# A change to a kernel

A Trainium2 kernel in raw Bass. Each change is traced through the code before it is run; then its result is given, and at the end why.

## The inputs

From the reference program:

~~~python
D_MODEL = 1024
BATCH = 1
SEQ = 1024
DEPTH = 1
DEC_BATCH = 1
DEC_SEQ = 64
PAST_LEN = 2048
CHUNK = 64
HEAD_DIM = 64
N_HEADS_A = 8
N_IDX_HEADS = 8
IDX_DIM = 64
TOPK_MAX = 256
N_HEADS_B = 8
N_KV_B = 2
GROUP_B = N_HEADS_B // N_KV_B
WINDOW = 128
WINDOW_CHUNKS = WINDOW // CHUNK
NUM_BUCKETS = 32
MAX_DISTANCE = 1024
D_FF = 4 * D_MODEL
EPS = 1e-6
Q_BLOCK = 128
NEG_INF = -1e30
WIDTH_A = N_HEADS_A * HEAD_DIM
WIDTH_B = N_HEADS_B * HEAD_DIM
SPLITS = (WIDTH_A, HEAD_DIM, HEAD_DIM, N_IDX_HEADS * IDX_DIM, IDX_DIM, N_IDX_HEADS,
          WIDTH_B, N_KV_B * HEAD_DIM, N_KV_B * HEAD_DIM, D_MODEL, D_MODEL)
IN_COLS = sum(SPLITS)
kernel_name = 'hybrid_stream_dsa_swa_step'
_drawn_inputs = setup_inputs
def setup_inputs(seed: int = 0) -> dict:
    key = jax.random.key(seed)
    ks = jax.random.split(key, 24)
    f32 = jnp.float32
    def nrm(k, shape, s):
        return jax.random.normal(k, shape, f32) * s
    w_c = min(WINDOW, PAST_LEN)
    return {
        'x_prompt': nrm(ks[0], (BATCH, SEQ, D_MODEL), 1.0),
        'x_sample': nrm(ks[1], (DEC_BATCH, DEC_SEQ, D_MODEL), 1.0),
        'cache_k_a': nrm(ks[2], (DEPTH, DEC_BATCH, PAST_LEN, HEAD_DIM), 1.0),
        'cache_v_a': nrm(ks[3], (DEPTH, DEC_BATCH, PAST_LEN, HEAD_DIM), 1.0),
        'cache_kidx': nrm(ks[4], (DEPTH, DEC_BATCH, PAST_LEN, IDX_DIM), 1.0),
        'cache_k_win': nrm(ks[5], (DEPTH, DEC_BATCH, w_c, N_KV_B, HEAD_DIM), 1.0),
        'cache_v_win': nrm(ks[6], (DEPTH, DEC_BATCH, w_c, N_KV_B, HEAD_DIM), 1.0),
        'c_prompt': nrm(ks[7], (BATCH, D_MODEL), 1.0),
        'c_sample': nrm(ks[8], (DEC_BATCH, D_MODEL), 1.0),
        'w_ada': nrm(ks[9], (DEPTH, D_MODEL, 6 * D_MODEL), 0.5 * D_MODEL ** -0.5),
        'b_ada': nrm(ks[10], (DEPTH, 6 * D_MODEL), 0.02),
        'g_norm1': 1.0 + nrm(ks[11], (DEPTH, D_MODEL), 0.05),
        'w_in': nrm(ks[12], (DEPTH, D_MODEL, IN_COLS), D_MODEL ** -0.5),
        'w_oa': nrm(ks[13], (DEPTH, WIDTH_A, D_MODEL), WIDTH_A ** -0.5),
        'w_ob': nrm(ks[14], (DEPTH, WIDTH_B, D_MODEL), WIDTH_B ** -0.5),
        'w_out': nrm(ks[15], (DEPTH, D_MODEL, D_MODEL), D_MODEL ** -0.5),
        'sinks': nrm(ks[16], (DEPTH, N_HEADS_B), 1.0),
        'rel_table': nrm(ks[17], (NUM_BUCKETS, N_HEADS_A + N_HEADS_B), 0.5),
        'g_norm2': 1.0 + nrm(ks[18], (DEPTH, D_MODEL), 0.05),
        'w_up': nrm(ks[19], (DEPTH, D_MODEL, D_FF), D_MODEL ** -0.5),
        'w_down': nrm(ks[20], (DEPTH, D_FF, D_MODEL), D_FF ** -0.5),
        'g_final': 1.0 + nrm(ks[21], (D_MODEL,), 0.05),
    }
def setup_inputs(seed=0):
    import zlib
    import numpy as np
    out = dict(_drawn_inputs(seed))
    spreads = {}
    factors = {'cache_k_a': 3.769,
     'cache_v_a': 3.176,
     'cache_kidx': 3.468,
     'sinks': 22.651,
     'rel_table': 4.677}
    for name, (base, spread) in spreads.items():
        noise = np.random.default_rng([zlib.crc32(name.encode()), seed]).standard_normal(out[name].shape)
        drawn = base * np.exp(spread * noise) if base else spread * noise
        out[name] = jnp.asarray(drawn.astype(out[name].dtype))
    for name, factor in factors.items():
        out[name] = (out[name] * factor).astype(out[name].dtype)
    return out
~~~

## The kernel

This version passes the check below. Parts that the changes do not touch are left out, as marked.

~~~python
from contextlib import ExitStack, contextmanager
import concourse.bass as bass
from concourse import mybir
F32 = mybir.dt.float32
F32R = mybir.dt.float32r
I32 = mybir.dt.int32
ALU = mybir.AluOpType
ACT = mybir.ActivationFunctionType
AX = mybir.AxisListType.X
P = 128
DM = 1024
SEQ = 1024
# ... lines 13 to 30 left out
ACTW = KT * TOK
# ... lines 32 to 75 left out
def attention_units():
    units = []
    for br in "ab":
        for pair in range(4):
            heads = [2 * pair, 2 * pair + 1]
            if br == "a":
# ... lines 82 to 85 left out
            for lanes, i in plan:
                w = P * (i + 1) if br == "a" else (P if i == 0 else 2 * P)
                units.append(dict(br=br, pair=pair, heads=lanes, lanes=len(lanes), blk=i, w=w))
            units.append(dict(br=br, pair=pair, heads=heads, lanes=1, blk=None, w=SKEYS if br == "a" else 3 * CHUNK))
    piece = group = 0
    weighs = [0, 0]
    for n, u in enumerate(units + [None] * 4):
        if u:
            u["n"] = n
            u["pieces"] = []
            for c0 in range(0, u["w"], 1024):
                u["pieces"].append((piece, c0, min(1024, u["w"] - c0)))
                piece += 1
            tiles = [(lane, kb) for lane in range(u["lanes"]) for kb in range(-(-u["w"] // P))]
            u["groups"] = []
            for k0 in range(0, len(tiles), 4):
                u["groups"].append((group, weighs[group % 2], tiles[k0:k0 + 4]))
                weighs[group % 2] += 1
                group += 1
        for m, last in enumerate(units[k] if 0 <= k < len(units) else None for k in (n - 2, n - 3, n - 4)):
# ... lines 106 to 108 left out
    return units
def hybrid_step(nc, x_prompt, x_sample, cache_k_a, cache_v_a, cache_kidx, cache_k_win, cache_v_win,
# ... lines 111 to 114 left out
    with ExitStack() as ctx:
        ARENA, ARENA_AT = 53200, 16512
        ctx.enter_context(nc.sbuf_tensor("arena", [P, ARENA], F32))
        def at(name, shape, dt, off):
            size = 1
            for s in shape[1:]:
                size *= s
            assert off + size <= ARENA, name
            return nc.alloc_sbuf_tensor_at(name, shape, dt, offset=ARENA_AT + 4 * off)
        A, B, C = 0, 2 * ACTW, 4 * ACTW
# ... lines 125 to 130 left out
        def keep(name, shape, dt=F32):
            size = 1
            for s in shape[1:]:
                size *= s
            t = at(name, shape, dt, small[0])
            small[0] += -(-size // 8) * 8
            return t
        ident = keep("ident", [P, P])
        swap = keep("swap", [P, P])
        swap_r = keep("swap_r", [P, P], F32R)
        diag_r = keep("diag_r", [P, P], F32R)
        z_out_at = small[0]
        z_out = keep("z_out", [P, 2, TOK])
        modT = keep("modT", [P, 48, 2])
        gain1 = keep("gain1", [P, KT, 2])
        gain2 = keep("gain2", [P, KT, 2])
        vecT = keep("vecT", [P, 80])
        sig_c = keep("sig_c", [P, 16])
        siluT = keep("siluT", [P, 16])
        w_tok = keep("w_tok", [P, NT, 8])
        row_sq = keep("row_sq", [P, NT])
        row_rstd = keep("row_rstd", [P, NT])
        key_bits = keep("key_bits", [P, NSEL], I32)
        bit = keep("bit", [P, 1], I32)
        cand = keep("cand", [P, NSEL], I32)
        flip = keep("flip", [P, NSEL], I32)
        thresh = keep("thresh", [P, NSEL], I32)
        count = keep("count", [P, NSEL])
        accept = keep("accept", [P, NSEL], I32)
        need = keep("need", [P, NSEL])
        key_low = keep("key_low", [P, NSEL], I32)
# ... lines 162 to 173 stand in the diff
        nsink_pair = keep("nsink_pair", [P, 4])
        ada_w = [at(f"ada_w{s}", [P, KT, 512], F32, B + 4096 * s) for s in range(2)]
        xT_out = [at(f"xT_out{s}", [P, KT, P], F32, B + 10240 + 1024 * s) for s in range(2)]
        h_f = [at(f"h_f{s}", [P, KT, P], F32, B + (12288, 14480)[s]) for s in range(2)]
        x_sq = at("x_sq", [P, DM], F32, B + 13312)
        vec_rows = at("vec_rows", [80, P], F32, B + 14336)
        table_sb = at("table_sb", [NBUCKETS, 16], F32, B + 14464)
        onehot = at("onehot", [NBUCKETS, RELS], F32, B + 14480)
        bias_rows = at("bias_rows", [16, RELS], F32, A)
        mod_rows = at("mod_rows", [2, 6 * DM], F32, C)
        x_tok = [at(f"x_tok{s}", [P, DM], F32, x_at) for s, x_at in
                 enumerate((C + 6144, C + 7168, B + 8192, B + 9216, z_out_at, z_out_at + 1024))]
        h_hi = at("h_hi", [P, KT, TOK], F32R, A)
        h_lo = at("h_lo", [P, KT, TOK], F32R, A + ACTW)
# ... lines 188 to 204 left out
        count_dump = at("count_dump", [P, SEL_W], F32, B)
        sign_dump = [at(f"sign_dump{s}", [P, SKEYS], F32, B + 12480 - s * SKEYS) for s in range(2)]
        kA_hi = at("kA_hi", [P, TOK], F32R, A)
        kA_lo = at("kA_lo", [P, TOK], F32R, A + 1088)
        kv_tok = at("kv_tok", [P, NT, P], F32, A + 2176)
        vb_tok = at("vb_tok", [P, NT, P], F32, A + 3328)
        cacheV = at("cacheV", [P, 16, HD], F32, A + 4480)
        biasA = [at(f"biasA{s}", [P, SEQ], F32, A + 5504 + 1024 * s) for s in range(2)]
        q_raw = at("q_raw", [P, TOK], F32, A + 7552)
        q_hl = [at(f"q_hl{s}", [P, TOK], F32R, (A + 8640, A + 9728, W + 3264, W + 4352, A + 4480, A + 5568)[s])
# ... lines 215 to 220 stand in the diff
        y_tok = [at(f"y_tok{s}", [P, NT, P], F32, (A + 16192, W + 2112, A + 1152)[s]) for s in range(3)]
        y_hi = [at(f"y{b}_hi", [P, 4, TOK], F32R, B + ACTW * n) for n, b in enumerate("AB")]
        y_lo = [at(f"y{b}_lo", [P, 4, TOK], F32R, B + ACTW * n + 4352) for n, b in enumerate("AB")]
        kAS_hi = at("kAS_hi", [P, PAST], F32R, B + ACTW)
        kAS_lo = at("kAS_lo", [P, PAST], F32R, B + ACTW + 2048)
        biasS = at("biasS", [P, SKEYS], F32, B + ACTW + 4096)
        tok_raw = [at(f"tok_raw{m}", [P, TOK], F32, (B + 7424, A + 8640, A + 9728, A + 10816)[m]) for m in range(4)]
        kA_raw = at("kA_raw", [P, TOK], F32, B + 6336)
        cacheA = at("cacheA", [P, 16, 2, HD], F32, B + 14912)
        kidx_tok = at("kidx_tok", [P, NT, P], F32, B + 3136)
# ... lines 231 to 236 left out
        biasBS = at("biasBS", [P, 4, 3 * CHUNK], F32, A)
        vwin = at("vwin", [P, P], F32, A + 768)
        kwin_d = at("kwin_d", [P, 2, 2, HD], F32, A + 896)
        kB_raw = at("kB_raw", [P, 2, TOK], F32, A + 4480)
        m_hi = at("m_hi", [P, KT, TOK], F32R, A)
        m_lo = at("m_lo", [P, KT, TOK], F32R, A + ACTW)
# ... lines 243 to 251 left out
        rstd_b = at("rstd_b", [P, TOK], F32, A + 3264)
        h2_n = at("h2_n", [P, 2, TOK], F32, A + 4352)
        h2_f = at("h2_f", [P, 2, TOK], F32, A + 6528)
        ones = at("ones", [P, P], F32, A + 8704)
        u_hi = at("u_hi", [P, 4, TOK], F32R, A)
        u_lo = at("u_lo", [P, 4, TOK], F32R, A + 4352)
        u_relu = at("u_relu", [P, 2, 368], F32, A + 8832)
        u_sq = at("u_sq", [P, 2, 368], F32, A + 9568)
        g_fin = at("g_fin", [P, DM], F32, A + 11016)
        y_sq = [at(f"y_sq{s}", [P, DM], F32, A + (12040, 15144)[s]) for s in range(2)]
        y_out = [at(f"y_out{s}", [P, DM], F32, A + 13064 + 1024 * s) for s in range(2)]
        fin_sq = at("fin_sq", [P, NT], F32, A + 15112)
        fin_rstd = at("fin_rstd", [P, NT], F32, A + 15128)
        psum = ctx.enter_context(nc.psum_tensor("psum", [P, 8, 512], F32))
        psum_w = psum[:, :, :].rearrange("p b c -> p (b c)")
        def bank(b, n=512, rows=slice(0, P)):
            return psum_w[rows, 512 * b:512 * b + n]
        zT = nc.dram_tensor("zT_scratch", (NTILE * P, TOK), F32, kind="Internal")
        xTd = nc.dram_tensor("xT_scratch", (DM, TOK), F32, kind="Internal")
        relF = nc.dram_tensor("rel_bias_scratch", (16, RELS), F32, kind="Internal")
        names = {}
        def sem(name):
            if name not in names:
                names[name] = ctx.enter_context(nc.semaphore(name))
            return names[name]
        block = ctx.enter_context(nc.Block())
        units = attention_units()
        NU = len(units)
        starts = [u["n"] + 1 for u in units if u["blk"] is None]
# ... lines 281 to 293 stand in the diff
            blk = min(n, P)
            return ap.rearrange("p (b c) -> p b c", c=blk)[:, :, ::-1]
        def blocks(ap, n):
            return ap.rearrange("p (b c) -> p b c", c=min(n, P))
        def pair_slot(pair):
            return 0 if pair % 2 == 0 else (1 if pair < 4 else 2)
        def q_slot(hh):
            return 2 * pair_slot(hh // 2) + hh % 2
        def through(n):
            return units[n - 1]["pieces"][-1][0] + 1
# ... lines 304 to 309 left out
        def sel_cols(n):
            if n < NSEL - 1:
                return slice(SEL_OFF[SEL_BLOCKS[n]], SEL_OFF[SEL_BLOCKS[n]] + P * (SEL_BLOCKS[n] + 1)), slice(0, P)
            return slice(SEL_SAMPLE, SEL_SAMPLE + SKEYS), slice(0, DEC)
        @block.sync
        def _(sp):
            jobs = Count()
            raw_in = sem("raw_in0"), sem("raw_in1")
            def twice(dst, make_src, signal):
                for half in range(2):
                    sp.dma_start(dst(slice(64 * half, 64 * half + 64)), make_src(half)).then_inc(signal, 16)
# ... lines 321 to 384 left out
            twice(lambda r: kI_raw[r, :], lambda half: bass.AP(zT, T_KI * P * TOK, [[TOK, HD], [1, TOK]]), sem("kI_in"))
            for half in range(2):
                sp.dma_start(cacheI[:, :, half, :], cache_kidx[0, 0].rearrange("(t p) d -> p t d", p=P))\
# ... lines 388 to 394 left out
            for n, b in enumerate(SEL_BLOCKS + [NBLK]):
# ... lines 396 to 398 left out
                twice(lambda r: qI_raw[r, :, 0:w],
                      lambda half: bass.AP(zT, T_QI * P * TOK + b * P, [[TOK, HD], [HD * TOK, 8], [1, w]]), sem("qI_in"))
# ... lines 401 to 406 left out
            twice(lambda r: kA_raw[r, :], lambda half: bass.AP(zT, T_KV * P * TOK, [[TOK, HD], [1, TOK]]), sem("kA_in"))
            for half in range(2):
                sp.dma_start(cacheA[:, :, half, :], cache_k_a[0, 0].rearrange("(t p) d -> p t d", p=P))\
# ... lines 410 to 418 left out
            def load_q(hh):
# ... lines 420 to 422 left out
                twice(lambda r: q_raw[r, :], lambda half: bass.AP(zT, row * TOK, [[TOK, HD], [1, TOK]]), sem("q_in"))
            def load_bias(pair):
                for half in range(2):
                    hh = 2 * pair + half
                    if pair:
                        sp.wait_ge(sem("biased"), starts[pair - 1] + (8, 12)[half])
                    sp.dma_start(biasA[half][:, :], bass.AP(relF, hh * RELS + REL0 - (SEQ - P) - (P - 1), [[1, P], [1, SEQ]]))\
                        .then_inc(sem(f"biasA_in{half}"), 16)
                if pair:
                    sp.wait_ge(sem("biased"), starts[pair])
                twice(lambda r: biasS[r, :],
                      lambda half: bass.AP(relF, (2 * pair + half) * RELS + REL0 - PAST - (DEC - 1), [[1, DEC], [1, SKEYS]]),
# ... lines 435 to 456 left out
            sp.wait_ge(sem("y_done"), NA)
            for half in range(2):
                r = slice(64 * half, 64 * half + 64)
                sp.dma_start(kwin_d[:, :, half, :], cache_k_win[0, 0]).then_inc(sem("kwin_in"), 16)
                sp.dma_start(kB_raw[r, :, :], bass.AP(zT, T_KB * P * TOK, [[TOK, HD], [HD * TOK, 2], [1, TOK]]))\
                    .then_inc(sem("kB_in"), 16)
                sp.dma_start(biasBS[r, :, :], bass.AP(relF, (8 + half) * RELS + REL0 - P - (DEC - 1),
# ... lines 464 to 476 left out
            for g, _ in units[NA - 1]["turn"]:
# ... lines 478 to 514 left out
        def _(pl):
# ... lines 516 to 554 left out
            for hh in range(16):
# ... lines 556 to 560 left out
                if hh % 2 == 1:
                    pair = hh // 2
                    if pair >= 2:
                        pl.wait_ge(sem("piece_made"), through(starts[pair - 1]))
                    for half in range(2):
                        pl.tensor_copy(q_pair[pair_slot(pair)][:, 64 * half:64 * half + 64],
                                       q_hl[q_slot(hh - 1 + half)][:, 0:DEC].bitcast(F32)).then_inc(sem("q_pair_done"), 1)
# ... lines 568 to 572 left out
        def _(pe):
# ... lines 574 to 590 left out
            def project(trips, after=None):
                with loop(pe, trips, dict(per)) as i:
                    for u in range(2):
                        start_job()
                        for g, (c0, n) in enumerate(GROUPS):
                            group_product(u, KT, range(KT), slice(0, P), h_hi, h_lo, range(KT), c0, n, 3 * u + g, first=(g == 0))
# ... lines 597 to 602 left out
            for m in range(5):
                ins = pe.matmul(bank(m, n_rel, slice(0, 16)), table_sb[:, :], onehot[:, n_rel * m:n_rel * (m + 1)],
# ... lines 605 to 610 left out
            def ada(n, in_count, slot):
                pe.wait_ge(sem(f"ada_in{slot}"), in_count)
                pe.wait_ge(sem("ada_out"), n)
                for k in range(KT):
                    ins = pe.matmul(bank(6 + slot, 512, slice(0, 2)), siluT[:, k::KT], ada_w[slot][:, k, :],
# ... lines 616 to 715 left out
            for m in range(4):
# ... lines 717 to 720 left out
                for t in range(NT):
                    n = P if t < NBLK else DEC
                    ins = pe.transpose(bank(b0, 1152, slice(0, n))[:, t * P:t * P + P], tok_raw[m][:, t * P:t * P + n], ident[:, :])
                ins.then_inc(sem("tok_turned"), 1)
            for name, v in (("tok_done", 4), ("kA_lo_done", 1), ("kAS_lo_done", 2), ("mask_ready", 1), ("cacheV_in", 16)):
                pe.wait_ge(sem(name), v)
            def logits(u):
                pair = u["pair"] + 4 * (u["br"] == "b")
                if u["blk"] is None:
                    pe.wait_ge(sem("q_pair_done"), 2 * (pair + 1))
                    queries = [q_pair[pair_slot(pair)][:, :]]
                else:
                    q0 = TOK - P - P * u["blk"]
                    hh = [8 * (u["br"] == "b") + h for h in u["heads"]]
                    pe.wait_ge(sem("q_split"), hh[-1] + 1)
# ... lines 736 to 744 stand in the diff
                                 for cc in range(0, w, 512)]
                    elif u["br"] == "a":
                        for cc in range(0, w, 512):
                            n, k0 = min(512, w - cc), c0 + cc
                            parts.append((cc, n, kAS_hi[:, k0:k0 + n], kAS_lo[:, k0:k0 + n]) if k0 < PAST
                                         else (cc, n, kA_hi[:, SEQ:TOK], kA_lo[:, SEQ:TOK]))
                    elif u["blk"] is not None:
                        k0 = max(0, u["blk"] - 1) * P
                        parts = [(0, w, kB_hi[:, g, k0:k0 + w], kB_lo[:, g, k0:k0 + w])]
                    else:
                        parts = [(0, P, kBS_hi[:, g, :], kBS_lo[:, g, :]),
# ... lines 756 to 762 stand in the diff
                            pe.matmul(out, q, khi, start=True, stop=False)
                            ins = pe.matmul(out, q, klo, start=False, stop=not (masked or diag))
                            if masked:
                                m0 = (SEL_SAMPLE if u["blk"] is None else SEL_OFF[u["blk"]]) + c0 + cc
                                ins = pe.matmul(out, swap_r[:, :], selmask[:, m0:m0 + n], start=False, stop=True)
                            if diag:
                                ins = pe.matmul(psum_w[:, out0 + w - P:out0 + w], swap_r[:, :], diag_r[:, :],
                                                start=False, stop=True)
                    ins.then_inc(sem("piece_made"), 1)
            def values(u, kb):
                own = u["w"] - P * kb < P
                if u["br"] == "a":
                    tok = kv_tok[:, kb if u["blk"] is not None else NBLK, HD:P]
                    return tok[0:DEC] if own else (tok if u["blk"] is not None else cacheV[:, kb, :])
                g = u["pair"] // 2
                c = slice(g * HD, g * HD + HD)
                if u["blk"] is not None:
                    return vb_tok[:, max(0, u["blk"] - 1) + kb, c]
                return vb_tok[0:DEC, NBLK, c] if own else vwin[:, c]
            def turn_probs(u, g, tiles):
                s, k = g % 2, g // 2
# ... lines 784 to 790 stand in the diff
                s, k = g % 2, g // 2
                pe.wait_ge(sem(f"turn_read{s}"), k + 1)
                last = -(-u["w"] // P) - 1
                for m, (lane, kb) in enumerate(tiles):
                    n = min(P, u["w"] - P * kb)
                    ins = pe.matmul(bank(6 + u["n"] % 2)[:, HD * lane:HD * lane + HD], probT[s][0:n, m * P:m * P + P],
                                    values(u, kb), start=(kb == 0), stop=(kb == last))
                ins.then_inc(sem(f"probT_used{s}"), 1)
            def turn_outputs(pair, part):
                pe.wait_ge(sem("y_done"), starts[pair + 1])
                for g, tl in units[starts[pair + 1] - 1]["turn"][part:part + 1]:
# ... lines 802 to 807 left out
            def weigh_all(u):
                groups = u["groups"]
                if u["n"] >= 2:
                    pe.wait_ge(sem("y_done"), u["n"] - 1)
                for k, (g, before, tiles) in enumerate(groups):
                    weigh(u, g, before, tiles)
                    if k + 2 < len(groups):
                        turn_probs(u, groups[k + 2][0], groups[k + 2][2])
            logits(units[0])
            logits(units[1])
            for u in units:
                n = u["n"]
# ... lines 820 to 829 stand in the diff
                    turn_outputs(pair, part)
                if n + 1 == NA:
                    pe.wait_ge(sem("kwin_in"), 32)
                    pe.wait_ge(sem("piece_biased"), through(NA))
                    for g in range(2):
                        ins = pe.transpose(bank(0)[:, g * P:g * P + P], kwin_d[:, g, :, :].rearrange("p a d -> p (a d)"), ident[:, :])
                    ins.then_inc(sem("kwin_turned"), 1)
                    pe.wait_ge(sem("kB_lo_done"), 2)
# ... lines 838 to 843 stand in the diff
            for g, _ in units[NU - 1]["turn"]:
                pe.wait_ge(sem(f"turn_read{g % 2}"), g // 2 + 1)
            per_mix = {jobs: 2, uses: 12}
            with loop(pe, 4, per_mix):
                for u in range(2):
                    start_job()
                    for g, (c0, n) in enumerate(GROUPS):
                        for br in range(2):
                            group_product(u, KT, range(4 * br, 4 * br + 4), slice(0, P), y_hi[br], y_lo[br], range(4),
                                          c0, n, 2 * g + br, first=(g == 0 and br == 0))
            with loop(pe, 4, dict(per)):
                for u in range(2):
                    start_job()
                    for g, (c0, n) in enumerate(GROUPS):
                        if u == 0:
                            pe.wait_ge(sem("mixed"), 6 + 22 + g)
                        group_product(u, KT, range(KT), slice(0, P), m_hi, m_lo, range(KT), c0, n, 3 * u + g, first=(g == 0))
# ... lines 861 to 868 left out
            with loop(pe, 8, {jobs: 8, uses: 36, u_made: 12}):
                for d in range(4):
                    start_job()
                    for g, (c0, n) in enumerate(GROUPS):
                        group_product(d % 2, KT, range(KT), slice(0, P), h2_hi, h2_lo, range(KT), c0, n, 3 * (d % 2) + g,
                                      first=(g == 0))
                for d in range(4):
                    start_job()
                    for q in range(2):
                        for g, (c0, n) in enumerate(GROUPS):
                            if d == 0 and q == 0:
                                pe.wait_ge(sem("u_done"), u_made.n + (10 + g))
                            group_product(d % 2, 4, range(4), slice(q * P, q * P + P), u_hi, u_lo, range(4),
                                          c0, n, 3 * q + g, first=(q == 0 and g == 0))
            pe.wait_ge(sem("bank_free"), uses.n + NBANK)
            for t in range(NT):
# ... lines 885 to 887 left out
                for k in range(KT):
                    ins = pe.transpose(bank(2 * (t % 4), 1024, slice(0, n))[:, k * P:k * P + P], xT[:, k, t * P:t * P + n], ident[:, :])
                ins.then_inc(sem("fin_turned"), 1)
        @block.scalar
        def _(ac):
# ... lines 893 to 895 left out
            for m in range(5):
                n = RELS // 5
                ins = ac.activation(bias_rows[:, n * m:n * m + n], bank(m, n, slice(0, 16)), ACT.Copy)
# ... lines 899 to 909 left out
            def ada_out(n, slot):
                ac.wait_ge(sem("ada_used"), n + 1)
                ac.activation(mod_rows[:, bass.ds(n * 512, 512)] if not isinstance(n, int) else mod_rows[:, n * 512:n * 512 + 512],
                              bank(6 + slot, 512, slice(0, 2)), ACT.Copy).then_inc(sem("ada_out"), 1)
# ... lines 914 to 998 left out
            keys_hi(kA_hi[:, :], kA_raw[:, :], "kA_in", 32, "kA_hi_done")
            for m in range(2):
                keys_hi(kAS_hi[:, 1024 * m:1024 * m + 1024], bank(6, 1024), "cacheA_turned", m + 1, "kAS_hi_done")
            ac.activation(selmask[DEC:P, SEL_SAMPLE:SEL_W], selmask[0:DEC, SEL_SAMPLE:SEL_W].bitcast(F32), ACT.Copy)\
                .then_inc(sem("mask_ready"), 1)
            ac.wait_ge(sem("tok_done"), 4)
            def q_hi(hh):
                ac.wait_ge(sem("q_in"), 32 * (hh + 1))
                if hh >= 4:
                    ac.wait_ge(sem("q_pair_done"), 2 * (hh // 2 - 1))
# ... lines 1009 to 1018 stand in the diff
                        sink = sink_b[:, u["heads"][lane]:u["heads"][lane] + 1] if u["blk"] is not None \
                            else sink_pair[:, u["pair"]:u["pair"] + 1]
                        ins = ac.activation(esink[:, s, lane:lane + 1], sink, ACT.Exp, bias=nmax[:, s, lane:lane + 1])
                ins.then_inc(sem("probs_made"), 1)
            def copy_turned(g, before, n):
                if g % 2 == 0:
                    return
                ac.wait_ge(sem("turned1"), g // 2 + 1)
                if before:
                    ac.wait_ge(sem("probT_used1"), before)
                ac.activation(probT[1][:, 0:n], bank(5, n), ACT.Copy).then_inc(sem("turn_read1"), 1)
            def turn_hi(pair, part):
                br, m = divmod(pair, 4)
                if pair == 0 and part == 0:
                    ac.wait_ge(sem("out_stored"), 16 * 12)
                for g, tl in units[starts[pair + 1] - 1]["turn"][part:part + 1]:
                    c0, n = tl[0] * P, min(4 * P, TOK - tl[0] * P)
                    ac.wait_ge(sem(f"turned{g % 2}"), g // 2 + 1)
                    ac.activation(blocks(y_hi[br][:, m, c0:c0 + n], n), forward(bank(4 + g % 2, n), n), ACT.Copy).then_inc(sem("turn_hi"), 1)
            q_hi(0)
            q_hi(1)
            ac.wait_ge(sem("sink_ready"), 1)
            probs(units[0])
            probs(units[1])
            for u in units:
                n = u["n"]
                for g, before, tiles in u["groups"][:2]:
                    copy_turned(g, before, P * len(tiles))
                if ahead(n):
                    probs(ahead(n))
                for g, before, tiles in u["groups"][2:]:
                    copy_turned(g, before, P * len(tiles))
                for pair in range(7):
                    for half in range(2):
                        if n == starts[pair] + 3 + 3 * half:
                            q_hi(2 * pair + 2 + half)
                for pair, part in turned_after(n):
                    turn_hi(pair, part)
                if n + 1 == NA:
                    ac.wait_ge(sem("kB_in"), 32)
                    keys_hi(kB_hi[:, :, :], kB_raw[:, :, :], "piece_made", through(NA), "kB_hi_done")
# ... lines 1060 to 1065 stand in the diff
            with loop(ac, 4, {mixes: 6, gates: 32}) as i:
                for u in range(2):
                    ac.wait_ge(sem(f"gate_in{u}"), gates.n + 32)
                    ac.activation(gate[u][:, :, :], gate[u][:, :, :], ACT.Sigmoid).then_inc(sem("gates_ready"), 1)
                    for g, (c0, n) in enumerate(GROUPS):
                        ac.wait_ge(sem("mix_summed"), mixes.next())
                        ac.activation(m_hi[:, bass.ds(i * 2 + u, 1), c0:c0 + n], mixS[(3 * u + g) % 2][:, 0:n].unsqueeze(1), ACT.Copy)\
                            .then_inc(sem("m_hi_done"), 1)
            sums = Count(GROUPS_BEFORE_OUT + NBANK)
            squares = Count()
            with loop(ac, 4, {sums: 6, squares: 2}) as i:
# ... lines 1077 to 1083 left out
            for k in range(KT):
                ac.wait_ge(sem("h2_scaled"), k + 1)
                for c, s in ((slice(0, SEQ), 0), (slice(SEQ, TOK), 1)):
# ... lines 1087 to 1102 left out
            def fin_square(t):
                n = P if t < NBLK else DEC
                ac.wait_ge(sem("fin_turned"), t + 1)
                ac.activation(y_sq[t % 2][0:n, :], bank(2 * (t % 4), 1024, slice(0, n)), ACT.Square,
# ... lines 1107 to 1115 left out
        def _(dv):
# ... lines 1117 to 1183 left out
            for m in range(2):
                c = slice(1024 * m, 1024 * m + 1024)
# ... lines 1186 to 1250 left out
            act_sel = slice(DVE_SEL, NSEL)
# ... lines 1252 to 1268 left out
            keys_lo(kA_lo[:, :], kA_raw[:, :], kA_hi[:, :], "kA_hi_done", 1, "kA_lo_done")
            for m in range(2):
                c = slice(1024 * m, 1024 * m + 1024)
                keys_lo(kAS_lo[:, c], bank(6, 1024), kAS_hi[:, c], "kAS_hi_done", m + 1, "kAS_lo_done")
            for m, dst in enumerate((kv_tok, kidx_tok, kb_tok, vb_tok)):
                dv.wait_ge(sem("tok_turned"), m + 1)
                b0 = 3 * (m % 2)
                dv.tensor_copy(dst[:, 0:NBLK, :].rearrange("p t c -> p (t c)"), bank(b0, 1024))
                dv.tensor_copy(dst[0:DEC, NBLK, :], bank(b0 + 2, P, slice(0, DEC))).then_inc(sem("tok_done"), 1)
            dv.wait_ge(sem("biasB_in"), 16)
# ... lines 1279 to 1298 stand in the diff
                    for g, _, _ in units[m]["groups"][-2:]:
                        dv.wait_ge(sem(f"turned{g % 2}"), g // 2 + 1)
                if u["br"] == "a" and u["blk"] is not None:
                    c = slice(SEQ - P - P * u["blk"], SEQ)
                    for h in u["heads"]:
                        dv.wait_ge(sem(f"biasA_in{h % 2}"), 16 * (u["pair"] + 1))
                    biases = [biasA[h % 2][:, c] for h in u["heads"]]
                elif u["br"] == "a":
                    dv.wait_ge(sem("biasS_in"), 32 * (u["pair"] + 1))
                    biases = [biasS[:, :]]
                elif u["blk"] is not None:
                    biases = [biasB[:, h, (P if u["blk"] == 0 else 0):2 * P] for h in u["heads"]]
                else:
                    dv.wait_ge(sem("biasBS_in"), 32)
                    biases = [biasBS[:, u["pair"], :]]
# ... lines 1314 to 1321 stand in the diff
                if between:
                    inverse(between)
                dv.wait_ge(sem("piece_biased"), u["pieces"][-1][0] + 1)
                lanes = slice(0, u["lanes"])
                top = mx[:, s, lanes]
                if len(u["pieces"]) > 1:
                    link(dv.tensor_reduce(mx[:, s, 3:4], mx[:, s, 0:3], AX, ALU.max))
                    top = mx[:, s, 3:4]
                if u["br"] == "a":
                    ins = dv.tensor_scalar(nmax[:, s, lanes], top, -1.0, None, ALU.mult)
                else:
                    h, pr = u["heads"][0], u["pair"]
                    nsink = nsink_b[:, h:h + 2] if u["blk"] is not None else nsink_pair[:, pr:pr + 1]
                    ins = dv.scalar_tensor_tensor(nmax[:, s, lanes], top, -1.0, nsink, ALU.mult, ALU.min)
                ins.then_inc(sem("biased"), 1)
            def copy_turned(g, before, n):
                if g % 2:
                    return
                dv.wait_ge(sem("turned0"), g // 2 + 1)
                if before:
                    dv.wait_ge(sem("probT_used0"), before)
                dv.tensor_copy(probT[0][:, 0:n], bank(4, n)).then_inc(sem("turn_read0"), 1)
            def turn_lo(pair, part):
                br, m = divmod(pair, 4)
                for g, tl in units[starts[pair + 1] - 1]["turn"][part:part + 1]:
                    c0, n = tl[0] * P, min(4 * P, TOK - tl[0] * P)
                    dv.wait_ge(sem("turn_hi"), 3 * pair + part + 1)
# ... lines 1349 to 1355 stand in the diff
                g, before, _ = u["groups"][-1]
                dv.wait_ge(sem(f"probT_used{g % 2}"), before + 1)
                if u["blk"] is None:
                    for half in range(2):
                        r = slice(64 * half, 64 * half + 64)
                        ins = dv.tensor_scalar(y[0:DEC, NBLK, HD * half:HD * half + HD], bank(6 + n % 2, HD, r),
                                               rden[r, s, 0:1], None, ALU.mult)
                elif u["lanes"] == 2:
                    ins = dv.tensor_tensor(y[:, u["blk"], :].rearrange("p (l d) -> p l d", l=2),
                                           bank(6 + n % 2, P).rearrange("p (l d) -> p l d", l=2),
                                           rden[:, s, :].unsqueeze(2).broadcast_to([P, 2, HD]), ALU.mult)
                else:
                    c = HD * (u["heads"][0] % 2)
                    ins = dv.tensor_scalar(y[:, u["blk"], c:c + HD], bank(6 + n % 2, HD), rden[:, s, 0:1], None, ALU.mult)
                ins.then_inc(sem("y_done"), 1)
            biased(units[0])
            biased(units[1])
            for u in units:
                n = u["n"]
                for g, before, tiles in u["groups"][:2]:
                    copy_turned(g, before, P * len(tiles))
                denominator(u)
                if ahead(n):
                    biased(ahead(n), between=u)
                else:
                    inverse(u)
                for g, before, tiles in u["groups"][2:]:
                    copy_turned(g, before, P * len(tiles))
                if n != NA:
                    normalised(u if n < NA else units[n - 1])
                for pair, part in turned_after(n):
                    turn_lo(pair, part)
                if n + 1 == NA:
                    keys_lo(kB_lo[:, :, :], kB_raw[:, :, :], kB_hi[:, :, :], "kB_hi_done", 1, "kB_lo_done")
                    keys_lo(kBS_lo[:, :, :].rearrange("p g k -> p (g k)"), bank(0, 2 * P),
# ... lines 1391 to 1396 stand in the diff
            dv.sem_inc(sem("mixed"), 6)
            uses.n = 3 * 32
            mixes, gates = Count(), Count()
            with loop(dv, 4, {uses: 12, mixes: 6, gates: 2}) as i:
                for u in range(2):
                    dv.wait_ge(sem("gates_ready"), gates.next())
                    for g, (c0, n) in enumerate(GROUPS):
                        s = (3 * u + g) % 2
                        dv.wait_ge(sem("acc_full"), uses.next() + 1)
                        dv.tensor_tensor(mixA[s][:, 0:n], bank(2 * g, n), gate[u][:, 0, c0:c0 + n], ALU.mult)\
# ... lines 1407 to 1484 left out
            for t in range(NT):
# ... lines 1486 to 1492 left out
                dv.scalar_tensor_tensor(y_out[t % 2][0:n, :], bank(2 * (t % 4), 1024, slice(0, n)), fin_rstd[0:n, t:t + 1],
# ... lines 1494 to 1514 left out
~~~

## The check

Each version is built for the chip and then run in the instruction-level simulator with its race detector on. The run must end, and the outputs must be finite and agree with the reference within bounds. A version can fail by a data race, a semaphore race, a deadlock, NaN or inf, wrong values, a read of memory that it has not written, or a refusal by the build. The simulator fills memory that was never written with NaN and refuses most reads of bytes that still belong to an earlier tile.

## Change 1, to the kernel above

~~~diff
--- before.py
+++ after.py
@@ -162,12 +162,12 @@
         key_carry = keep("key_carry", [P, NSEL], I32)
         above = keep("above", [P, NSEL], I32)
         normal = keep("normal", [P, NSEL])
-        mx = keep("mx", [P, 3, 4])
-        nmax = keep("nmax", [P, 3, 2])
-        rsum = keep("rsum", [P, 3, 2])
-        esink = keep("esink", [P, 3, 2])
-        den = keep("den", [P, 3, 2])
-        rden = keep("rden", [P, 3, 2])
+        mx = keep("mx", [P, 4, 4])
+        nmax = keep("nmax", [P, 4, 2])
+        rsum = keep("rsum", [P, 4, 2])
+        esink = keep("esink", [P, 4, 2])
+        den = keep("den", [P, 4, 2])
+        rden = keep("rden", [P, 4, 2])
         sink_b = keep("sink_b", [P, 8])
         sink_pair = keep("sink_pair", [P, 4])
         nsink_b = keep("nsink_b", [P, 8])
@@ -215,6 +215,7 @@
                 for s in range(6)]
         q_pair = [at(f"q_pair{s}", [P, P], F32R, (A + 10816, W + 5440, A + 6656)[s]) for s in range(3)]
         logit = [at(f"logit{s}", [P, 1024], F32, A + 10944 + 1024 * s) for s in range(3)]
+        logit_b = [at(f"logit_b{s}", [P, 512], F32, A + 10944 + 512 * s) for s in range(4)]
         logit_s = at("logit_s", [P, SKEYS], F32, W)
         logit_w = at("logit_w", [P, 3 * CHUNK], F32, A + 6784)
         probT = [at(f"probT{s}", [P, 4 * P], F32, A + 15168 + 512 * s) for s in range(2)]
@@ -281,13 +282,22 @@
         starts = [0] + starts
         NA = starts[4]
         def ahead(n):
-            return units[n + 2] if n + 2 < (NA if n < NA else NU) else None
+            k = n + (2 if n < NA else 3)
+            return units[k] if k < (NA if n < NA else NU) else None
         def turned_after(n):
             return [(p - 1, n - starts[p] - 1) for p in range(1, 8) if 1 <= n - starts[p] <= 3]
         def buffer(u):
             if u["blk"] is None:
                 return logit_s if u["br"] == "a" else logit_w
-            return logit[u["n"] % 3]
+            return logit[ring(u)] if u["br"] == "a" else logit_b[ring(u)]
+        def ring(u):
+            return u["n"] % 3 if u["br"] == "a" else (u["n"] - NA) % 4
+        def lane_at(u, lane):
+            return (512 if u["br"] == "a" else 256) * lane
+        def piece_at(u, piece):
+            return 1024 * (piece % 2) if u["br"] == "a" else 512 * ((piece - through(NA)) % 4)
+        def reuses(u, piece):
+            return piece - (1 if u["br"] == "a" else 3)
         mix_free = [max(g // 2 + 1 for g, _, _ in units[NU - 1]["groups"] + units[NU - 2]["groups"] + units[NU - 3]["groups"]
                         if g % 2 == s) for s in range(2)]
         def forward(ap, n):
@@ -736,9 +746,8 @@
                     queries = [q_hl[q_slot(h)][:, q0:q0 + P] for h in hh]
                 g = u["pair"] // 2
                 for piece, c0, w in u["pieces"]:
-                    if piece >= 2:
-                        pe.wait_ge(sem("piece_biased"), piece - 1)
-                    base = 2 * (piece % 2)
+                    if reuses(u, piece) > 0:
+                        pe.wait_ge(sem("piece_biased"), reuses(u, piece))
                     parts = []
                     if u["br"] == "a" and u["blk"] is not None:
                         parts = [(cc, min(512, w - cc), kA_hi[:, cc:cc + min(512, w - cc)], kA_lo[:, cc:cc + min(512, w - cc)])
@@ -756,7 +765,7 @@
                                  (P, DEC, kB_hi[:, g, SEQ:TOK], kB_lo[:, g, SEQ:TOK])]
                     for lane, q in enumerate(queries):
                         for cc, n, khi, klo in parts:
-                            out0 = 512 * (base + lane)
+                            out0 = piece_at(u, piece) + lane_at(u, lane)
                             out = psum_w[:, out0 + cc:out0 + cc + n]
                             masked = u["br"] == "a" and (u["blk"] is None or u["blk"] >= 2)
                             diag = u["br"] == "a" and not masked and cc + n == w
@@ -784,7 +793,7 @@
                 if k:
                     pe.wait_ge(sem(f"turn_read{s}"), k)
                 for m, (lane, kb) in enumerate(tiles):
-                    n, c = min(P, u["w"] - P * kb), 512 * lane + P * kb
+                    n, c = min(P, u["w"] - P * kb), lane_at(u, lane) + P * kb
                     ins = pe.transpose(bank(4 + s, 512, slice(0, n))[:, m * P:m * P + P], buffer(u)[:, c:c + n], ident[:, :])
                 ins.then_inc(sem(f"turned{s}"), 1)
             def weigh(u, g, before, tiles):
@@ -820,10 +829,10 @@
                 pe.wait_ge(sem("probs_made"), n + 1)
                 for g, _, tiles in u["groups"][:2]:
                     turn_probs(u, g, tiles)
+                if ahead(n):
+                    logits(ahead(n))
                 if n > NA:
                     weigh_all(units[n - 1])
-                if ahead(n):
-                    logits(ahead(n))
                 if n < NA:
                     weigh_all(u)
                 for pair, part in turned_after(n):
@@ -838,6 +847,7 @@
                     pe.wait_ge(sem("vwin_in"), 16)
                     logits(units[n + 1])
                     logits(units[n + 2])
+                    logits(units[n + 3])
             weigh_all(units[NU - 1])
             for part in range(3):
                 turn_outputs(7, part)
@@ -1009,10 +1019,10 @@
                     ac.wait_ge(sem("piece_made"), through(starts[hh // 2 - 1]))
                 ac.activation(q_hl[q_slot(hh)][:, :], q_raw[:, ::-1], ACT.Copy).then_inc(sem("q_hi"), 1)
             def probs(u):
-                s = u["n"] % 3
+                s = ring(u)
                 ac.wait_ge(sem("biased"), u["n"] + 1)
                 for lane in range(u["lanes"]):
-                    x = buffer(u)[:, 512 * lane:512 * lane + u["w"]]
+                    x = buffer(u)[:, lane_at(u, lane):lane_at(u, lane) + u["w"]]
                     ins = ac.activation(x, x, ACT.Exp, bias=nmax[:, s, lane:lane + 1], accum_out=rsum[:, s, lane:lane + 1])
                 if u["br"] == "b":
                     for lane in range(u["lanes"]):
@@ -1060,6 +1070,7 @@
                     keys_hi(kBS_hi[:, :, :].rearrange("p g k -> p (g k)"), bank(0, 2 * P), "kwin_turned", 1, "kB_hi_done")
                     probs(units[n + 1])
                     probs(units[n + 2])
+                    probs(units[n + 3])
             for part in range(3):
                 turn_hi(7, part)
             mixes, gates = Count(), Count()
@@ -1279,20 +1290,20 @@
             link(dv.memset(biasB[64:P, :, 3 * CHUNK:4 * CHUNK], NEG))
             link(dv.memset(biasB[0:64, :, 0:CHUNK], NEG))
             def denominator(u):
-                s, L = u["n"] % 3, slice(0, u["lanes"])
+                s, L = ring(u), slice(0, u["lanes"])
                 dv.wait_ge(sem("probs_made"), u["n"] + 1)
                 if u["br"] == "b":
                     dv.tensor_tensor(den[:, s, L], rsum[:, s, L], esink[:, s, L], ALU.add).then_inc(sem("den_made"), 1)
             def inverse(u):
-                s, L = u["n"] % 3, slice(0, u["lanes"])
+                s, L = ring(u), slice(0, u["lanes"])
                 if u["br"] == "b":
                     dv.wait_ge(sem("den_made"), u["n"] - NA + 1)
                 total = den if u["br"] == "b" else rsum
                 dv.reciprocal(rden[:, s, L], total[:, s, L]).then_inc(sem("inverse_made"), 1)
             def biased(u, between=None):
-                s, n = u["n"] % 3, u["n"]
+                s, n = ring(u), u["n"]
                 if n >= 3:
-                    g = units[n - 3]["groups"][-1][0]
+                    g = units[n - 3 if u["br"] == "a" else max(n - 4, NA - 1)]["groups"][-1][0]
                     dv.wait_ge(sem(f"turned{g % 2}"), g // 2 + 1)
                 if u["blk"] is None and n >= starts[1]:
                     m = [p["n"] for p in units if p["blk"] is None and p["n"] < n][-1]
@@ -1314,8 +1325,8 @@
                 for m, (piece, c0, w) in enumerate(u["pieces"]):
                     dv.wait_ge(sem("piece_made"), piece + 1)
                     for lane, bias in enumerate(biases):
-                        o = 512 * lane + c0
-                        ins = dv.tensor_tensor_reduce(out=buffer(u)[:, o:o + w], in0=bank(2 * (piece % 2) + lane, w),
+                        o, at_ps = lane_at(u, lane) + c0, piece_at(u, piece) + lane_at(u, lane)
+                        ins = dv.tensor_tensor_reduce(out=buffer(u)[:, o:o + w], in0=psum_w[:, at_ps:at_ps + w],
                                                       in1=bias[:, c0:c0 + w], scale=1.0, scalar=-3e38, op0=ALU.add,
                                                       op1=ALU.max, accum_out=mx[:, s, m + lane:m + lane + 1])
                     ins.then_inc(sem("piece_biased"), 1)
@@ -1349,7 +1360,7 @@
                     dv.tensor_tensor(blocks(y_lo[br][:, m, c0:c0 + n], n), forward(bank(4 + g % 2, n), n),
                                      blocks(y_hi[br][:, m, c0:c0 + n].bitcast(F32), n), ALU.subtract).then_inc(sem(f"turn_read{g % 2}"), 1)
             def normalised(u):
-                n, s = u["n"], u["n"] % 3
+                n, s = u["n"], ring(u)
                 pair = u["pair"] + 4 * (u["br"] == "b")
                 y = y_tok[pair_slot(pair)]
                 dv.wait_ge(sem("inverse_made"), n + 1)
@@ -1391,6 +1402,7 @@
                             kBS_hi[:, :, :].rearrange("p g k -> p (g k)"), "kB_hi_done", 2, "kB_lo_done")
                     biased(units[n + 1])
                     biased(units[n + 2])
+                    biased(units[n + 3])
             normalised(units[NU - 1])
             for part in range(3):
                 turn_lo(7, part)
~~~

### Trace

1. The hunks in the diff's order.
- `mx`, `nmax`, `rsum`, `esink`, `den`, `rden`: three slots become four.
- `logit_b`: four names of 512 floats at A+10944, over `logit`.
- `ahead`: a distance of 3 for n >= NA. New helpers `ring`, `lane_at`, `piece_at`, `reuses`; `buffer` uses `ring`.
- `logits`: the wait on `piece_biased` and the PSUM offsets, banks 0 to 3.
- `turn_probs`: the lane offset.
- PE loop: `logits(ahead(n))` moves in front of `weigh_all(units[n - 1])`. The hand-over adds `logits(units[n + 3])`.
- ACT: the slot and offsets in `probs`, and one more `probs` at the hand-over.
- DVE: slots in `denominator`, `inverse`, `biased`, `normalised`, the `turned` wait, the PSUM operand, and one more `biased` at the hand-over.

2. Space. `keep` rounds sizes to 8 words: `mx` goes from 12 (16 reserved) to 16, and the others from 6 (8 reserved) to 8. Nothing moves. `logit_b` ends at A+10944+2048 = A+12992, inside the range of `logit`, which ends at A+14016. No space is gained or lost.

3. Unit counts. For branch b, a block unit has `nsink_b[:, h:h + 2]` against `nmax[:, s, lanes]`, so it must have two lanes. Blocks have 128 tokens, so SEQ = 1024 gives 8 of them, and one sample unit is appended after them. A b pair is therefore 9 units: starts[5] = NA+9, starts[6] = NA+18, starts[7] = NA+27, NU = NA+36. The plan's own lines are left out, but the output tiles of all 8 blocks must be filled. Every b unit has w <= 256, hence one piece, so `piece - through(NA)` equals n - NA.

4. Do two lanes in one PSUM bank disturb each other? Lane 0 is at columns 0 to 255 and lane 1 at 256 to 511. The second lane's `start=True` clears the bits of the whole bank. The lane loop is outermost, so lane 0's `klo` product with `stop` has already been issued; the Trainium skill states that matmuls start and complete in program order and that clearing touches bits, not data. Lane 0's finished sums stay.

5. May PE overwrite a bank still being read? For b piece p, the wait is `piece_biased >= p - 3`, so pieces 0 to p-4 are biased, and p-4 is the previous user of the same bank. For the first pieces, the hand-over waits `piece_biased >= through(NA)`, and `kB_lo_done >= 2` frees bank 0 from the kwin transposes. DVE reads bank k only after `piece_made`, which is signalled after both lanes. No bank is shared at once.

6. Slots in SBUF. `biased(NA+k)` waits on the last group of units max(n-4, NA-1). For k = 0 to 3 that is unit NA-1, whose transposes come after those of every earlier a unit on PE, so the old `logit` bytes are consumed. For k = 4 it is unit NA, the same slot. At DVE trip n, `nmax` of slot (n+3)%4 belonged to unit n-1; `denominator(u)` waited `probs_made >= n + 1`, so ACT has read it. `rsum` of unit n-1 is read by `inverse(units[n - 1])` in the trip before, and `probs(units[n + 3])` waits on `biased`, which follows. `rden` of unit n-1 is read by `normalised` in trip n, before `inverse` of unit n+3. These close.

7. Is every unit issued once? The hand-over takes NA, NA+1, NA+2; trip NA takes `ahead` = NA+3; trip NU-4 takes NU-1; later trips get None. All three engines use the same `ahead`. For a, n = NA-2 and NA-1 give None as before. This closes.

8. The move of `logits` before `weigh_all(units[n - 1])`. `logits(units[n + 3])` needs `biased` of piece n-1 only, done trips earlier, so the weighing is not needed first. But it also needs queries: `pe.wait_ge(sem("q_split"), hh[-1] + 1)`. Are the queries of the next pair ready one unit sooner than before?

9. ACT's order in a trip: `copy_turned` of the first groups, then `if ahead(n): probs(ahead(n))`, then the remaining copies, then `if n == starts[pair] + 3 + 3 * half: q_hi(2 * pair + 2 + half)`. The diff leaves the q_hi lines as they were.
 For pair 4, starts[4] = NA: `q_hi(10)` is issued at trip NA+3 and `q_hi(11)` at trip NA+6, after that trip's `probs`.
 At trip NA+6, `ahead` is unit NA+9, the first unit of pair 5. In the old code it was NA+8, the sample unit of pair 4, and NA+9 came at trip NA+7, with q_hi(11) already issued.

10. Follow trip NA+6. Unit NA+9 is a block unit of b with heads 2 and 3, so hh = [10, 11].
 - ACT runs `probs(units[NA+9])`, which waits `biased >= NA+10`.
 - DVE signals that in `biased(units[NA+9])`, after `dv.wait_ge(sem("piece_made"), piece + 1)`.
 - PE signals that piece in `logits(units[NA+9])`, after `q_split >= 12`.
 - `q_split` for head 11 concerns `q_hl[q_slot(11)]`, which ACT fills with `ac.activation(q_hl[q_slot(hh)][:, :], q_raw[:, ::-1], ACT.Copy)` inside `q_hi(11)`.
 - `q_hi(11)` stands behind the waiting `probs` on ACT.
 The Trainium skill states that the ScalarE queue is strict FIFO, so `q_hi(11)` cannot pass the wait.

11. Can `q_split` reach 12 without `q_hi(11)`? The lines that raise it are left out. The hi copy signals `q_hi`, and the split must follow it, since the remainder is the raw query less the rounded one; a `q_split` not tied to it would not have guarded PE's read of `q_hl` in the passing code. No other printed line writes that slot with head 11.

12. Could the transition into pair 4 hang earlier? `q_hi(8)` and `q_hi(9)` are issued in the trips starts[3]+3 and +6. The 4 pairs of a have longer plans: the `biased` counts `starts[pair - 1] + (8, 12)` imply more than 12 units, and the ahead distance there is still 2. The hand-over comes after them, so NA, NA+1 and NA+2 have their queries. The first meeting point is trip NA+6, and pairs 5 and 6 would repeat it.

13. Weighing. PSUM sharing, slot reuse and layout close. The lookahead of three is not matched by the query preparation on ACT: the cycle ACT `probs` -> DVE `biased` -> PE `logits` -> `q_split` -> ACT `q_hi(11)` holds on every schedule, as each wait sits in program order. No earlier race or bad value was found, so the forecast is that the run stops for ever in trip NA+6.

Verdict before the run: it deadlocks (chance of passing: 4 in 100).

### Result

The version deadlocked.

~~~text
DeadlockException: Deadlock detected!
simulate(): machine quiescent with 18 timeline(s) still parked — deadlock:
  core 0 I-4150: parked on SemWait { wait: SyncWait { sync_type: semaphore, id: 143, ant_name: Some("q_split"), wait_mode: sem_ge_imm, wait_value: Some(12), wait_reg: None }, receive_overhead_ns: 12 }
  core 0 I-505: parked on SemWait { wait: SyncWait { sync_type: semaphore, id: 143, ant_name: Some("q_split"), wait_mode: sem_ge_imm, wait_value: Some(12), wait_reg: None }, receive_overhead_ns: 0 }
  core 0 I-6962: parked on SemWait { wait: SyncWait { sync_type: semaphore, id: 146, ant_name: Some("biased"), wait_mode: sem_ge_imm, wait_value: Some(62), wait_reg: None }, receive_overhead_ns: 8 }
  core 0 I-8999: parked on SemWait { wait: SyncWait { sync_type: semaphore, id: 171, ant_name: Some("piece_made"), wait_mode: sem_ge_imm, wait_value: Some(70), wait_reg: None }, receive_overhead_ns: 7 }
[cut]
~~~

## Trying a fix

Steps 9 and 10 found it. `q_split` 12 is the wait of `logits(units[NA+9])`. With NA = 52, `biased` 62 is `probs` of that unit; `piece_made` 70 is its `biased`. The second `q_split` wait is likely the next query load. The message is cut. `q_hi(11)` must precede that `probs`.

~~~diff
--- before.py
+++ after.py
@@ -1061,5 +1061,5 @@
                 for pair in range(7):
                     for half in range(2):
-                        if n == starts[pair] + 3 + 3 * half:
+                        if n == starts[pair] + 3 + (3 if pair < 4 else 2) * half:
                             q_hi(2 * pair + 2 + half)
                 for pair, part in turned_after(n):
~~~

For pairs 4 to 6 the second `q_hi` now runs at the end of trip starts[pair] + 5, directly after `probs` of the pair's sample unit and before `probs` of the next pair's first unit, as in the passing code. Its slot is free: `piece_made` up to starts[hh // 2 - 1] was reached trips before, and for head 11, whose slot lies over `kB_raw`, the reads of `kB_raw` at the hand-over lie before the `biased` waits that ACT has passed. Each `q_hi` still runs once. The risk is a left-out wait before the query load, or a hidden race among four slots. Chance of passing: 88 in 100.

The patched version passed the check.

The run confirms that issuing `q_hi(11)` one trip earlier opens the ring. The patch cures the fault (not run on a chip). It adds no wait and keeps the distance of three and the four slots. The odd head's copy loses one trip of slack behind its query load, whose lines are partly left out; the reading of the second parked `q_split` as the next query load remains a guess. The plan lines of branch a are left out, so NA = 52 is inferred: `biased` 62 is NA+10, and `piece_made` 70 fits it, since four pairs of 12 block pieces and 3 sample pieces give through(NA) = 60.

## Why change 1 failed

A copy that an engine makes in program order has to stand before any wait that needs its result. The rule comes from the code, with the Trainium skill's statement that the ScalarE queue is strict FIFO. Before the change, the distance of two kept it: for pairs 5 to 7, ACT took up the pair's first unit one trip after `q_hi` of that pair's odd head. A chip would hang too, since program order and semaphores alone close the ring (not run).

The trace in hindsight. Step 10 decided it, and the parked values agree with it. One detail of step 6 is false: for a b unit `inverse` reads `den`, and `rsum` is read by `denominator`, in the same trip; the conclusion of that step stands. Step 3 inferred the b pairs' units with the plan lines left out, and step 11 inferred that `q_split` needs `q_hi(11)`. The message fits the first, and the patched version, which changes only the trips of `q_hi(11)`, `q_hi(13)` and `q_hi(15)`, bears out the second. It keeps the four-slot ring and the shared banks, so the conclusions of steps 4 to 6 met no objection in the simulator.

To carry over. When a change lets one engine's loop run a unit further ahead, recompute at which trip each input of the first unit of the next group is prepared, and check that on the same FIFO queue the preparation stands before the work that waits for it.
